# A change to a kernel

A Trainium2 kernel in Tile. Each change is traced through the code before it is run; then its result is given, and at the end why.

## The inputs

From the reference program:

~~~python
D_MODEL = 1024
BATCH = 1
SEQ = 256
DEPTH = 1
MOBA_HEADS = 8
MOBA_HEAD_DIM = 64
MOBA_WIDTH = MOBA_HEADS * MOBA_HEAD_DIM
MOBA_BLOCK = 256
MOBA_TOPK = 3
MOBA_Q_CHUNK = 16
ROPE_THETA = 10000.0
GLA_HEADS = 4
GLA_DK = D_MODEL // 4
GLA_DV = D_MODEL // 2
GLA_HEAD_K = GLA_DK // GLA_HEADS
GLA_HEAD_V = GLA_DV // GLA_HEADS
GLA_GATE_RANK = 16
GLA_GATE_NORM = 16.0
GLA_CHUNK = 64
N_BRANCH = 2
RMS_EPS = 1e-6
NEG_INF = -1e30
IN_SPLITS = (
    MOBA_WIDTH, MOBA_WIDTH, MOBA_WIDTH, MOBA_WIDTH,
    GLA_DK, GLA_DK, GLA_DV, GLA_DV,
    GLA_GATE_RANK,
    D_MODEL, D_MODEL,
)
N_IN = sum(IN_SPLITS)
kernel_name = "hybrid_moba_gla_gated_merge"
_drawn_inputs = setup_inputs
def setup_inputs(seed: int = 0) -> dict:
    key = jax.random.key(seed)
    ks = jax.random.split(key, 11)
    nrm = jax.random.normal
    return {
        "x": nrm(ks[0], (BATCH, SEQ, D_MODEL), jnp.float32),
        "norm_in_g": 1.0 + 0.01 * nrm(ks[1], (DEPTH, D_MODEL), jnp.float32),
        "w_in": nrm(ks[2], (DEPTH, D_MODEL, N_IN), jnp.float32) * D_MODEL ** -0.5,
        "b_merge": 0.01 * nrm(ks[3], (DEPTH, N_BRANCH, D_MODEL), jnp.float32),
        "w_gla_fg2": nrm(ks[4], (DEPTH, GLA_GATE_RANK, GLA_DK), jnp.float32) * GLA_GATE_RANK ** -0.5,
        "b_gla_fg": 0.1 * nrm(ks[5], (DEPTH, GLA_DK), jnp.float32),
        "gla_norm_g": 1.0 + 0.01 * nrm(ks[6], (DEPTH, GLA_HEAD_V), jnp.float32),
        "w_proj_a": nrm(ks[7], (DEPTH, MOBA_WIDTH, D_MODEL), jnp.float32) * MOBA_WIDTH ** -0.5,
        "w_proj_b": nrm(ks[8], (DEPTH, GLA_DV, D_MODEL), jnp.float32) * GLA_DV ** -0.5,
        "w_out": nrm(ks[9], (DEPTH, D_MODEL, D_MODEL), jnp.float32) * D_MODEL ** -0.5,
        "norm_f_g": 1.0 + 0.01 * nrm(ks[10], (D_MODEL,), jnp.float32),
    }
def setup_inputs(seed=0):
    import zlib
    import numpy as np
    out = dict(_drawn_inputs(seed))
    spreads = {}
    factors = {'norm_in_g': 8.0,
     'b_merge': 43.487,
     'b_gla_fg': 4.095,
     'gla_norm_g': 60.027,
     'norm_f_g': 34.052}
    for name, (base, spread) in spreads.items():
        noise = np.random.default_rng([zlib.crc32(name.encode()), seed]).standard_normal(out[name].shape)
        drawn = base * np.exp(spread * noise) if base else spread * noise
        out[name] = __import__('jax').numpy.asarray(drawn.astype(out[name].dtype))
    for name, factor in factors.items():
        out[name] = (out[name] * factor).astype(out[name].dtype)
    return out
~~~

## The kernel

This version passes the check below. Parts that the changes do not touch are left out, as marked.

~~~python
from contextlib import ExitStack
import numpy as np
import concourse.bass as bass
import concourse.tile as tile
from concourse import mybir
from concourse.masks import make_identity
from concourse._compat import with_exitstack
F32 = mybir.dt.float32
F32R = mybir.dt.float32r
BF16 = mybir.dt.bfloat16
I32 = mybir.dt.int32
AF = mybir.ActivationFunctionType
OP = mybir.AluOpType
AX = mybir.AxisListType
PSUM = bass.MemoryType.PSUM
P = 128
S = 256
NT = S // P
D = 1024
KD = D // P
H = 8
DH = 64
# ... lines 23 to 25 left out
CH = 64
NC = S // CH
LEVELS = (32, 16, 8, 4, 2, 1)
NL = len(LEVELS)
# ... lines 30 to 32 left out
C_GQ, C_GV, C_GG, C_FG, C_GA, C_GB = 2048, 2560, 3072, 3584, 3600, 4624
RANK = 16
def constants():
    half = DH // 2
    inv = (1.0 / (10000.0 ** (np.arange(half, dtype=np.float32) / np.float32(half)))).astype(np.float32)
    ang = np.arange(S, dtype=np.float32)[:, None] * inv[None, :]
    cos, sin = np.cos(ang).astype(np.float32), np.sin(ang).astype(np.float32)
    rope = np.concatenate([cos, cos, -sin, sin], axis=1)
    i = np.arange(P)
    causal = np.zeros((P, 2 * P), np.float32)
    causal[:, P:] = np.where(i[None, :] <= i[:, None], 0.0, NEG)
    t = np.arange(CH)
    w = np.zeros((CH, NL + 2, CH), np.float32)
    masks = np.zeros((CH, NL + 1, CH), np.int32)
    for n, step in enumerate(LEVELS):
        ref = (t // (2 * step)) * 2 * step + step - 1
        upper = t % (2 * step) >= step
        q = (t[:, None] > ref[None, :]) & (t[:, None] <= t[None, :])
        k = (t[:, None] > t[None, :]) & (t[:, None] <= ref[None, :])
        w[:, n] = np.where(upper[None, :], q, k)
        same = (t[:, None] // (2 * step)) == (t[None, :] // (2 * step))
        masks[:, n] = same & ~upper[:, None] & upper[None, :]
    w[:, NL] = t[:, None] <= t[None, :]
    w[:, NL + 1] = t[:, None] > t[None, :]
    masks[:, NL] = np.eye(CH)
    w = w.reshape(CH, -1)
    masks = masks.reshape(CH, -1)
    return {
        "rope": rope,
        "causal": causal,
        "sums": np.concatenate([w, w]),
        "masks": np.concatenate([masks, masks]),
    }
@with_exitstack
def layer(ctx, tc, x, norm_in_g, w_in, b_merge, w_fg2, b_fg, gla_g, w_pa, w_pb, w_out, norm_f_g,
          rope, causal, sums, masks, out):
    nc = tc.nc
    one = ctx.enter_context(tc.tile_pool(name="one", bufs=1))
    ring = ctx.enter_context(tc.tile_pool(name="ring", bufs=4))
    work = ctx.enter_context(tc.tile_pool(name="work", bufs=2))
    psum = ctx.enter_context(tc.tile_pool(name="psum", bufs=4, space=PSUM))
    ctx.enter_context(tc.manual_schedule())
    clock = [0.0]
    def mm(out, lhsT, rhs, start, stop):
        nc.tensor.matmul(out, lhsT, rhs, start=start, stop=stop)
        n = out.free_size() / 2400
        clock[0] += n if rhs.dtype == F32R else 4 * n
    def transpose(out, in_, identity):
        nc.tensor.transpose(out, in_, identity)
        clock[0] += 0.11
    def f32(ap):
        return ap.bitcast(F32)
    def flat(ap):
        return ap.rearrange("p a b -> p (a b)")
    def bank(name, tag="acc", bufs=4):
        return psum.tile([P, 512], F32, name=name, tag=tag, bufs=bufs)
    def small(name):
        return bank(name, "small", 3)
    chunks = []
    groups = []
    def group(kind, name, src, c0, n, nk, step=2):
        ids = []
        if kind == "F":
            parts = [(c0 + p, 256, k0, 4) for p in range(0, n, 256) for k0 in range(0, nk, 4)]
        else:
            parts = [(c0, n, k0, step) for k0 in range(0, nk, step)]
        for c, w, k0, k in parts:
            ids.append(len(chunks))
            chunks.append(dict(src=src, c0=c, n=w, k0=k0, nk=k))
        groups.append(dict(kind=kind, name=name, ids=ids, nk=nk))
    group("K", "mg", w_in, C_MG, 512, KD, 1)
    group("G", "gg", w_in, C_GG, 528, KD)
    group("F", "gqk", w_in, C_GQ, 512, KD)
    group("T", "mq", w_in, C_MQ, 512, KD)
    group("T", "mk", w_in, C_MK, 512, KD)
    group("T", "mv", w_in, C_MV, 512, KD)
    group("T", "gv", w_in, C_GV, 512, KD)
    for n, c in (("ga", C_GA), ("gb", C_GB)):
        for h in range(2):
            group("F", f"{n}{h}", w_in, c + h * 512, 512, KD)
# ... lines 113 to 128 stand in the diff
                c["src"][c["k0"] * P:(c["k0"] + c["nk"]) * P, c["c0"]:c["c0"] + c["n"]].rearrange(
                    "(k p) n -> p k n", p=P),
            )
            loaded[0] += 1
    def split_to(n):
# ... lines 134 to 166 stand in the diff
        (fgw[RANK:RANK + 1, :], b_fg),
# ... lines 168 to 174 stand in the diff
    ones = one.tile([P, P], F32, name="ones")
    nc.vector.memset(ones, 1.0)
    mhalf = one.tile([P, 4], F32, name="mhalf")
    nc.vector.memset(mhalf, -0.5)
    start = one.tile([P, 1], F32, name="start")
    nc.scalar.activation(start, mhalf[:, :1], AF.Sigmoid)
# ... lines 181 to 208 stand in the diff
    junk = one.tile([P, D], F32, name="junk", tag="m0")
    def squares(half):
        cs = slice(half * 512, half * 512 + 512)
        for t in range(NT):
            nc.scalar.activation(junk[:, :512], xt[:, t, cs], AF.Square, accum_out=ss[:, t, half:half + 1])
    def rms():
        nc.vector.tensor_add(rs, ss[:, :, 0], ss[:, :, 1])
        nc.vector.tensor_scalar(rs, rs, 1.0 / D, EPS, op0=OP.mult, op1=OP.add)
        nc.gpsimd.tensor_tensor(rs, rs, mhalf[:, :NT], op=OP.pow)
    def rms_rows():
        r = bank("r")
        for t in range(NT):
            diag = work.tile([P, P], F32, name="diag")
# ... lines 222 to 228 stand in the diff
    mgz = one.tile([P, HP, S], F32, name="mgz")
    ggz = one.tile([P, NT, 512], F32, name="ggz")
    gqT = one.tile([P, 2, S], F32, name="gqT")
    gkT = one.tile([P, 2, S], F32, name="gkT")
    oah = one.tile([P, HP, S], F32R, name="oah")
    oal = one.tile([P, HP, S], F32R, name="oal")
    obh = one.tile([P, GH, S], F32R, name="obh")
    obl = one.tile([P, GH, S], F32R, name="obl")
    qT = one.tile([P, HP, S], F32, name="qT")
    kT = one.tile([P, HP, S], F32, name="kT")
# ... lines 239 to 256 stand in the diff
            yield 0
    halves64 = [slice(0, 64), slice(64, 128)]
    def gla():
        yield from until("gg")
        yield 1.5
        tr = small("gft")
        for t in range(NT):
            transpose(tr[:RANK, t * P:(t + 1) * P], gfs[:, t, :], ident)
        nc.scalar.copy(gfT[:RANK, :], tr[:RANK, :S])
        yield 1.5
# ... lines 267 to 292 stand in the diff
        def halves(ap, n, which):
            return ap.rearrange("p g (b h j) -> p g b h j", h=2, j=n)[:, :, :, which, :]
        def factors(l):
            n = LEVELS[l]
            for ct in range(2):
                for which, src in ((0, k4), (1, q4)):
                    e = halves(ex[ct][:, :, l, :], n, which)
                    nc.vector.tensor_mul(e, e, halves(src[:, ct], n, which))
        order = [(t, ct) for t in range(NT) for ct in range(2)]
        ATr = AT.rearrange("p r t a s -> p r (t a) s")
        for l in range(NL):
            factors(l)
            yield 1
        last = NL * CH + CH - 1
        for ct in range(2):
            nc.vector.tensor_mul(KS[:, ct], ex[ct][:, :, NL + 1, :], k4[:, ct])
            nc.vector.tensor_mul(QP[:, ct], ex[ct][:, :, NL, :], q4[:, ct])
            nc.vector.tensor_scalar(K128[:, ct, :CH], KS[:, ct, 0, :], EX[ct][:, 1, last:last + 1], None, op0=OP.mult)
            nc.vector.tensor_scalar(Q128[:, ct, CH:], QP[:, ct, 3, :], EX[ct][:, 2, last:last + 1], None, op0=OP.mult)
# ... lines 312 to 341 stand in the diff
            nc.scalar.copy(ATf[64:, r, :, CH:], ATr[64:, r])
        yield 2
        a = [small(f"c{r}")[:, :256].rearrange("p (g t) -> p g t", t=P) for r in range(2)]
# ... lines 345 to 350 stand in the diff
        yield 3
        for t in range(NT):
            o = small("o")
            for h in range(GH):
                oo = o[:, h * P:(h + 1) * P]
                if t:
                    mm(oo, AT2[:, h % 2, h // 2, :], vals["GV"][:, 0, h * P:(h + 1) * P], start=True, stop=False)
                mm(oo, ATf[:, h % 2, t * 2 + h // 2, :], vals["GV"][:, t, h * P:(h + 1) * P], start=(t == 0), stop=True)
# ... lines 359 to 377 stand in the diff
        ready.add("ob")
    rotated = {}
    pvs = {}
    def rotary(name, dst):
        yield from until(name)
        yield 6
        for pair in range(2):
            tr = small("qk")
            for i in range(2):
# ... lines 387 to 421 stand in the diff
        pv = pvs[pair][rows, (h % 4 // 2) * S:(h % 4 // 2) * S + S]
        vs = slice(h * DH, (h + 1) * DH)
        mm(pv, vals["V"][:, 0, vs], pts[:, :S], start=True, stop=False)
        mm(pv[:, P:], vals["V"][:, 1, vs], pts[:, S:], start=False, stop=True)
# ... lines 426 to 435 stand in the diff
        for h in range(H):
            start_side(head(h))
# ... lines 438 to 443 stand in the diff
    def tick():
        for s in list(sides):
            if s[1] <= clock[0]:
                try:
                    s[1] = next(s[0]) + clock[0]
                except StopIteration:
                    sides.remove(s)
    def wait_for(*names):
        while not all(n in ready for n in names):
            clock[0] += 0.5
            tick()
    start_side(gla())
    start_side(rotary("mq", qT))
    start_side(rotary("mk", kT))
    start_side(attention())
    def after_rows(name, ps):
        if name == "gg":
            for t in range(NT):
                nc.vector.tensor_scalar(gfs[:, t, :], ps[t, 1][:, 248:264], rs[:, t:t + 1], None, op0=OP.mult)
            for t in range(NT):
                for b, n in ((0, 264), (1, 248)):
                    sgm = work.tile([P, 512], F32, name="sgm", tag="t512", bufs=4)
                    nc.scalar.activation(sgm[:, :n], ps[t, b][:, :n], AF.Sigmoid, scale=rs[:, t:t + 1])
                    nc.vector.scalar_tensor_tensor(ggz[:, t, b * 264:b * 264 + n], ps[t, b][:, :n], rs[:, t:t + 1],
                                                   sgm[:, :n], op0=OP.mult, op1=OP.mult)
                z = ggz[:, t, :].rearrange("p (h e) -> p h e", h=GH)
                nc.gpsimd.tensor_mul(z, z, ggb[:, None, :].to_broadcast([P, GH, GDV]))
        elif name in ("mq", "mk"):
            r = one.tile([P, NT, 512], F32, name="rot" + name, tag="V" if name == "mq" else "GV")
            rotated[name] = r
            for t in range(NT):
                b = work.tile([P, 512], F32, name="rotb", tag="t512", bufs=4)
                p4 = ps[t].rearrange("p (h a d) -> p h a d", a=2, d=32)
                b4 = b.rearrange("p (h a d) -> p h a d", a=2, d=32)
                r3 = r[:, t, :].rearrange("p (h d) -> p h d", d=64)
                cos = flat(ropet[:, t, 0:2, :])
                nc.vector.tensor_mul(r3, ps[t].rearrange("p (h d) -> p h d", d=64),
                                     cos[:, None, :].to_broadcast([P, H, 64]))
                for a in range(2):
                    nc.vector.tensor_mul(b4[:, :, a, :], p4[:, :, 1 - a, :],
                                         ropet[:, t, 2 + a:3 + a, :].to_broadcast([P, H, 32]))
                nc.gpsimd.tensor_add(r[:, t, :], r[:, t, :], b)
        elif name in ("mv", "gv"):
            if name == "mv":
                wait_for("mqT", "mkT")
            v = one.tile([P, NT, 512], F32, name=name, tag="V" if name == "mv" else "GV")
            vals["V" if name == "mv" else "GV"] = v
            for t in range(NT):
                nc.scalar.activation(v[:, t, :], ps[t], AF.Copy, scale=rs[:, t:t + 1])
        ready.add(name)
    rB2 = rB[:, None, :].to_broadcast([P, 2, S])
    def after_bank(name, b, ps):
        p2 = ps.rearrange("p (a s) -> p a s", s=S)
        if name == "gqk":
            nc.vector.scalar_tensor_tensor((gqT, gkT)[b], p2, (0.125, 1.0)[b], rB2, op0=OP.mult, op1=OP.mult)
        elif name[:2] in ("ga", "gb"):
            br = name[:2] == "gb"
# ... lines 501 to 509 stand in the diff
            nc.vector.tensor_mul(s, ps, s)
        elif name[:2] == "pb":
            d = int(name[2]) * 4 + b * 2
            def cut(ap):
                return flat(ap[:, d:d + 2, :])
            m = work.tile([P, 512], F32, name="m", tag="t512", bufs=4)
            nc.vector.tensor_mul(m, ps, cut(sg["gb"]))
            nc.vector.tensor_add(m, m, cut(sg["ga"]))
            nc.scalar.copy(cut(merged[0]), m)
            nc.vector.tensor_sub(cut(merged[1]), m, f32(cut(merged[0])))
    def three(o, ah, al, bh, bl, first, last):
        mm(o, ah, bh, start=first, stop=False)
        mm(o, ah, bl, start=False, stop=False)
        mm(o, al, bh, start=False, stop=last)
    for g in groups:
        ids, name = g["ids"], g["name"]
        if g["kind"] == "K":
            ps = [small(f"{name}{f}") for f in range(3)] + [bank(f"{name}3", "side", 1)]
# ... lines 528 to 542 stand in the diff
                    three(ps[f][:, :S], c["hi"][:, 0, fs], c["lo"][:, 0, fs], xh[:, k, :], xl[:, k, :],
                          k == 0, k == KD - 1)
            for f in range(4):
                nc.vector.tensor_mul(mgz[:, f, :], ps[f][:, :S], rB)
            sgm = one.tile([P, HP, S], F32, name="mgs", tag="m0")
            nc.scalar.activation(sgm, mgz, AF.Sigmoid)
            nc.gpsimd.tensor_mul(mgz, mgz, sgm)
            nc.vector.tensor_copy(sumsr, sumsf)
            for t in range(NT):
                r = flat(ropet[:, t])
                nc.vector.tensor_scalar(r, r, rs[:, t:t + 1], None, op0=OP.mult)
        elif g["kind"] == "G":
            ps = {(t, b): bank(f"{name}{t}{b}") for t in range(NT) for b in range(2)}
            for i in ids:
                prefetch(i)
                c = chunks[i]
                for kk in range(c["nk"]):
                    k = c["k0"] + kk
                    for t in range(NT):
                        ts = slice(t * P, (t + 1) * P)
                        for b in range(2):
                            bs = slice(b * 264, (b + 1) * 264)
                            three(ps[t, b][:, :264], xh[:, k, ts], xl[:, k, ts], c["hi"][:, kk, bs],
                                  c["lo"][:, kk, bs], k == 0, k == KD - 1)
                    tick()
            after_rows(name, ps)
        elif g["kind"] == "T":
            ps = [bank(f"{name}{t}") for t in range(NT)]
            for i in ids:
                prefetch(i)
                c = chunks[i]
                for kk in range(c["nk"]):
                    k = c["k0"] + kk
                    for t in range(NT):
                        ts = slice(t * P, (t + 1) * P)
                        three(ps[t], xh[:, k, ts], xl[:, k, ts], c["hi"][:, kk, :], c["lo"][:, kk, :],
                              k == 0, k == KD - 1)
                        tick()
            after_rows(name, ps)
        elif g["kind"] == "F":
            src = {"pa": (oah, oal), "pb": (obh, obl)}.get(name[:2], (xh, xl))
            if name == "ga0":
                sg["ga"] = one.tile([P, KD, S], F32, name="sa", tag="m0")
# ... lines 586 to 593 stand in the diff
            nk = g["nk"]
# ... lines 595 to 603 stand in the diff
                        c = chunks[i + k // 4]
                        three(o, c["hi"][:, k % 4, fs], c["lo"][:, k % 4, fs], src[0][:, k, :], src[1][:, k, :],
                              k == 0, k == nk - 1)
                        if k % 2 == 1:
# ... lines 608 to 631 stand in the diff
            ns = slice(n * 512, (n + 1) * 512)
            nc.vector.tensor_add(y[:, t, ns], po[t, n], xt[:, t, ns])
            nc.scalar.activation(junk[:, ns], y[:, t, ns], AF.Square, accum_out=fss[:, t, n:n + 1])
        nc.vector.tensor_add(frs[:, t:t + 1], fss[:, t, 0:1], fss[:, t, 1:2])
        nc.vector.tensor_scalar(frs[:, t:t + 1], frs[:, t:t + 1], 1.0 / D, EPS, op0=OP.mult, op1=OP.add)
        nc.gpsimd.tensor_tensor(frs[:, t:t + 1], frs[:, t:t + 1], mhalf[:, :1], op=OP.pow)
        for n in range(2):
            ns = slice(n * 512, (n + 1) * 512)
            nc.vector.scalar_tensor_tensor(y[:, t, ns], y[:, t, ns], frs[:, t:t + 1], nfb[:, ns],
                                           op0=OP.mult, op1=OP.mult)
            nc.sync.dma_start(out[t * P:(t + 1) * P, ns], y[:, t, ns])
_INS = ["x", "norm_in_g", "w_in", "b_merge", "w_gla_fg2", "b_gla_fg", "gla_norm_g", "w_proj_a", "w_proj_b",
        "w_out", "norm_f_g"]
_ROWS = ("b_gla_fg", "gla_norm_g", "norm_f_g")
def kernel(**inputs):
    import concourse.bacc as _bacc
    from concourse.bass_utils import run_bass_kernel_spmd as _run
    nc = _bacc.Bacc("TRN2", target_bir_lowering=False, num_devices=1)
    arrays, args = {}, []
    def given(name, a):
        arrays[f"in_{name}_dram"] = a
        args.append(nc.dram_tensor(f"in_{name}_dram", a.shape, mybir.dt.from_np(a.dtype), kind="ExternalInput").ap())
    for name in _INS:
        a = np.ascontiguousarray(inputs[name])
        if name == "norm_f_g":
            a = a[None]
        elif name not in _ROWS:
            a = a[0]
        given(name, np.ascontiguousarray(a))
    for name, a in constants().items():
        given(name, np.ascontiguousarray(a))
    args.append(nc.dram_tensor("out_0_dram", (S, D), F32, kind="ExternalOutput").ap())
    with tile.TileContext(nc) as tc:
        layer(tc, *args)
    r = _run(nc, [arrays], core_ids=[0])
    return r.results[0]["out_0_dram"].reshape(1, S, D)
~~~

## The check

Each version is built for the chip and then run in the instruction-level simulator with its race detector on. The run must end, and the outputs must be finite and agree with the reference within bounds. A version can fail by a data race, a semaphore race, a deadlock, NaN or inf, wrong values, a read of memory that it has not written, or a refusal by the build. The simulator fills memory that was never written with NaN and refuses most reads of bytes that still belong to an earlier tile. Tile gives a tile its slot at its first write; tiles of one tag take their slots in the order in which the code first writes them, while other ready work may be reordered; a deadlock over slots is found when the kernel is built.

## Change 1, to the kernel above

~~~diff
--- before.py
+++ after.py
@@ -113,16 +113,21 @@
     for h in range(2):
         group("F", f"pa{h}", w_pa, h * 512, 512, 4)
         group("F", f"pb{h}", w_pb, h * 512, 512, 4)
-    for h in range(2):
-        group("O", f"o{h}", w_out, h * 512, 512, KD)
+    oids = {}
+    for half in range(2):
+        for n in range(2):
+            for k in range(4 * half, 4 * half + 4, 2):
+                oids[n, k // 2] = len(chunks)
+                chunks.append(dict(src=w_out, c0=n * 512, n=512, k0=k, nk=2))
     WMAX = 1056
+    RAW, SPLIT = 5, 5
     loaded = [0]
     done = [0]
     def load_to(n):
         while loaded[0] < min(len(chunks), n):
             c = chunks[loaded[0]]
             size = c["nk"] * c["n"]
-            raw = ring.tile([P, WMAX], F32, name="raw", bufs=6)
+            raw = ring.tile([P, WMAX], F32, name="raw", bufs=RAW)
             c["raw"] = raw[:, :size]
             nc.sync.dma_start(
                 c["raw"].rearrange("p (k n) -> p k n", n=c["n"]),
@@ -134,33 +139,33 @@
         while done[0] < min(len(chunks), n):
             c = chunks[done[0]]
             size = c["nk"] * c["n"]
-            hi = ring.tile([P, WMAX], F32R, name="hi", bufs=4)
-            lo = ring.tile([P, WMAX], F32R, name="lo", bufs=4)
+            hi = ring.tile([P, WMAX], F32R, name="hi", bufs=SPLIT)
+            lo = ring.tile([P, WMAX], F32R, name="lo", bufs=SPLIT)
             nc.scalar.copy(hi[:, :size], c["raw"])
             nc.vector.tensor_sub(lo[:, :size], c["raw"], f32(hi[:, :size]))
             c["hi"] = hi[:, :size].rearrange("p (k n) -> p k n", n=c["n"])
             c["lo"] = lo[:, :size].rearrange("p (k n) -> p k n", n=c["n"])
             done[0] += 1
     def prefetch(i):
-        load_to(i + 5)
-        split_to(i + 3)
+        load_to(i + RAW)
+        split_to(i + SPLIT - 1)
     xt = one.tile([P, NT, D], F32, name="xt")
     xr = x.rearrange("(t p) d -> p t d", p=P)
-    vrow = one.tile([32, P], F32, name="vrow")
-    nc.scalar.dma_start(vrow[0:8, :], norm_in_g.rearrange("(k p) -> k p", p=P))
+    grow = one.tile([8, P], F32, name="grow")
+    brow = one.tile([16, P], F32, name="brow")
+    nc.scalar.dma_start(grow, norm_in_g.rearrange("(k p) -> k p", p=P))
     nc.sync.dma_start(xt[:, :, :512], xr[:, :, :512])
-    nc.scalar.dma_start(vrow[8:24, :], b_merge.rearrange("n (k p) -> (n k) p", p=P))
     load_to(2)
     nc.sync.dma_start(xt[:, :, 512:], xr[:, :, 512:])
-    load_to(6)
+    load_to(RAW)
     ropet = one.tile([P, NT, 4, 32], F32, name="ropet")
     causalt = one.tile([P, 2 * P], F32, name="causalt")
     sumsf = work.tile([P, 512], F32, name="sumsf", tag="t512", bufs=4)
     masksb = one.tile([P, NL + 1, CH], I32, name="masksb")
     fgw = one.tile([32, 256], F32, name="fgw")
     ggb = one.tile([P, GDV], F32, name="ggb")
-    nfb = one.tile([P, D], F32, name="nfb")
     small_loads = [
+        (brow, b_merge.rearrange("n (k p) -> (n k) p", p=P)),
         (ropet.rearrange("p t a b -> p t (a b)"), rope.rearrange("(t p) c -> p t c", p=P)),
         (ggb, gla_g.to_broadcast([P, GDV])),
         (fgw[0:RANK, :], w_fg2),
@@ -168,7 +173,6 @@
         (sumsf, sums),
         (flat(masksb), masks),
         (causalt, causal),
-        (nfb, norm_f_g.to_broadcast([P, D])),
     ]
     zero = one.tile([P, 512], BF16, name="zero")
     nc.vector.memset(zero, 0.0)
@@ -181,28 +185,29 @@
     ident = one.tile([P, P], F32, name="ident")
     make_identity(nc, ident)
     idle = small("idle")
-    for _ in range(8):
-        nc.tensor.matmul(idle, zero[:, :P], zero, start=True, stop=True)
+    def warm(n):
+        for _ in range(n):
+            nc.tensor.matmul(idle, zero[:, :P], zero, start=True, stop=True)
+    warm(8)
     xh = one.tile([P, KD, S], F32R, name="xh", tag="xh")
     xl = one.tile([P, KD, S], F32R, name="xl", tag="xl")
     vecs = one.tile([P, 24], F32, name="vecs")
-    vp = bank("vp")
-    transpose(vp[:, :24], vrow[:24, :], ident[:24, :24])
-    nc.vector.tensor_copy(vecs, vp[:, :24])
+    def vectors(rows, r0, n):
+        vp = bank("vp")
+        transpose(vp[:, :n], rows, ident[:n, :n])
+        nc.vector.tensor_copy(vecs[:, r0:r0 + n], vp[:, :n])
     def x_part(half):
-        for q in range(2 * half, 2 * half + 2):
-            xp = bank(f"xp{q}").rearrange("p (k s) -> p k s", s=S)
-            for kk in range(2):
-                for t in range(NT):
-                    k = 2 * q + kk
-                    transpose(xp[:, kk, t * P:(t + 1) * P], xt[:, t, k * P:(k + 1) * P], ident)
-            for kk in range(2):
-                k = 2 * q + kk
-                nc.scalar.activation(xh[:, k, :], xp[:, kk, :], AF.Copy, scale=vecs[:, k:k + 1])
-                nc.vector.scalar_tensor_tensor(xl[:, k, :], xp[:, kk, :], vecs[:, k:k + 1], f32(xh[:, k, :]),
-                                               op0=OP.mult, op1=OP.subtract)
-            if half == 0:
-                split_to(q + 1)
+        k0 = 4 * half
+        xp = [bank(f"xp{half}{b}").rearrange("p (k s) -> p k s", s=S) for b in range(2)]
+        for k in range(4):
+            for t in range(NT):
+                transpose(xp[k % 2][:, k // 2, t * P:(t + 1) * P], xt[:, t, (k0 + k) * P:(k0 + k + 1) * P], ident)
+        for k in range(4):
+            src, g = xp[k % 2][:, k // 2, :], vecs[:, k0 + k:k0 + k + 1]
+            nc.scalar.activation(xh[:, k0 + k, :], src, AF.Copy, scale=g)
+            nc.vector.scalar_tensor_tensor(xl[:, k0 + k, :], src, g, f32(xh[:, k0 + k, :]),
+                                           op0=OP.mult, op1=OP.subtract)
+            yield
     ss = one.tile([P, NT, 2], F32, name="ss")
     rs = one.tile([P, NT], F32, name="rs")
     rB = one.tile([P, S], F32, name="rB")
@@ -222,7 +227,12 @@
             nc.vector.tensor_scalar(diag, ident, rs[:, t:t + 1], None, op0=OP.mult)
             mm(r[:, t * P:(t + 1) * P], ones, diag, start=True, stop=True)
         nc.scalar.copy(rB, r[:, :S])
-    x_part(0)
+    vectors(grow, 0, 8)
+    squares(0)
+    for k, _ in enumerate(x_part(0)):
+        split_to(k + 1)
+        if k == 0:
+            warm(4)
     vals = {}
     sg = {}
     merged = []
@@ -239,18 +249,16 @@
     gfs = one.tile([P, NT, RANK], F32, name="gfs")
     gfT = one.tile([32, S], F32, name="gfT")
     sumsr = one.tile([P, 512], F32R, name="sumsr")
-    gs = one.tile([P, 2, NT, 256], F32R, name="gs")
+    gs = one.tile([P, 2, NT, 256], F32R, name="gs", tag="gs")
     EX = [one.tile([P, NC, 512], F32, name=f"EX{ct}", tag=f"EX{ct}") for ct in range(2)]
     KS = one.tile([P, 2, NC, CH], F32, name="KS")
     QP = one.tile([P, 2, NC, CH], F32, name="QP")
     K128 = one.tile([P, 2, P], F32, name="K128")
     Q128 = one.tile([P, 2, P], F32, name="Q128")
     AT = one.tile([P, 2, NT, 2, CH], F32, name="AT")
-    ATf = one.tile([P, 2, NT * 2, P], F32, name="ATf")
     AT2 = one.tile([P, 2, 2, P], F32, name="AT2")
     nc.gpsimd.memset(gfT, 1.0)
     nc.gpsimd.memset(AT, 0.0)
-    nc.gpsimd.memset(ATf, 0.0)
     ready = set()
     def until(*names):
         while not all(n in ready for n in names):
@@ -267,26 +275,32 @@
         fg = small("fg").rearrange("p (t c) -> p t c", t=NT)
         for t in range(NT):
             mm(fg[:, t, :], gfT[:RANK + 1, t * P:(t + 1) * P], fgw[:RANK + 1, :], start=True, stop=True)
-        a = work.tile([P, NT, 256], F32, name="fa", tag="t512", bufs=4)
-        g = work.tile([P, NT, 256], F32, name="fgg", tag="t512", bufs=4)
+        yield 0.8
+        a = work.tile([P, NT, 256], F32, name="fa", bufs=1)
+        g = work.tile([P, NT, 256], F32, name="fgg", bufs=1)
         nc.vector.tensor_scalar(g, fg, 0.0, None, op0=OP.min)
         nc.vector.scalar_tensor_tensor(a, g, 2.0, fg, op0=OP.mult, op1=OP.subtract)
+        yield 2.0
         nc.scalar.activation(a, a, AF.Exp)
         nc.scalar.activation(a, a, AF.Ln, bias=1.0)
+        yield 4.5
         nc.vector.tensor_sub(g, g, a)
         for r in range(2):
             rr, oo = halves64[r], halves64[1 - r]
             nc.vector.tensor_copy(gs[rr, r], g[rr])
             nc.vector.tensor_sub(gs[oo, r], g[rr], f32(gs[rr, r]))
-        yield 11
+        yield 4.5
         for ct in range(2):
             for c in range(NC):
                 e = small("e")
                 mm(e, gs[:, c % 2, c // 2, ct * P:(ct + 1) * P], sumsr, start=True, stop=True)
+                yield 0.6
                 nc.scalar.activation(EX[ct][:, c, :], e, AF.Exp, scale=1.0 / 16)
-                yield 0.9
+                yield 0.6
+        ATf = one.tile([P, 2, NT * 2, P], F32, name="ATf", tag="gs")
+        nc.gpsimd.memset(ATf, 0.0)
         yield from until("gqk")
-        yield 2
+        yield 1.5
         ex = [e.rearrange("p c (l t) -> p c l t", l=NL + 2) for e in EX]
         q4 = gqT.rearrange("p a (c t) -> p a c t", t=CH)
         k4 = gkT.rearrange("p a (c t) -> p a c t", t=CH)
@@ -312,30 +326,29 @@
         nc.gpsimd.tensor_copy(K128[:, :, CH:], KS[:, :, 1, :])
         nc.gpsimd.tensor_copy(Q128[:, :, :CH], QP[:, :, 2, :])
         yield 1
-        for l0 in range(0, NL + 1, 2):
-            ls = range(l0, min(l0 + 2, NL + 1))
-            a = [small(f"a{r}").rearrange("p (l g t) -> p l g t", l=2, t=CH) for r in range(2)]
-            for l in ls:
-                for g, (t, ct) in enumerate(order):
-                    for par in range(2):
-                        c = 2 * t + par
-                        for r in range(2):
-                            rows = halves64[r]
-                            if l < NL:
-                                lhs = rhs = ex[ct][rows, c, l, :]
-                            else:
-                                lhs, rhs = gkT[rows, ct, c * CH:(c + 1) * CH], gqT[rows, ct, c * CH:(c + 1) * CH]
-                            mm(a[r][halves64[par], l - l0, g, :], lhs, rhs, start=True, stop=True)
-                for r in range(2):
-                    nc.vector.copy_predicated(ATr[:, r], masksb[:, l:l + 1, :].to_broadcast([P, 4, CH]),
-                                              a[r][:, l - l0])
-                yield 1
+        for l in range(NL + 1):
+            a = [small(f"a{r}")[:, :256].rearrange("p (g t) -> p g t", t=CH) for r in range(2)]
+            for g, (t, ct) in enumerate(order):
+                for par in range(2):
+                    c = 2 * t + par
+                    for r in range(2):
+                        rows = halves64[r]
+                        if l < NL:
+                            lhs = rhs = ex[ct][rows, c, l, :]
+                        else:
+                            lhs, rhs = gkT[rows, ct, c * CH:(c + 1) * CH], gqT[rows, ct, c * CH:(c + 1) * CH]
+                        mm(a[r][halves64[par], g, :], lhs, rhs, start=True, stop=True)
+            yield 0.6
+            for r in range(2):
+                nc.vector.copy_predicated(ATr[:, r], masksb[:, l:l + 1, :].to_broadcast([P, 4, CH]), a[r])
+            yield 1
         ready.add("levels")
         a = [small(f"b{r}")[:64, :256].rearrange("p (g t) -> p g t", t=CH) for r in range(2)]
         for g, (t, ct) in enumerate(order):
             for r in range(2):
                 mm(a[r][:, g, :], KS[halves64[r], ct, 2 * t, :], QP[halves64[r], ct, 2 * t + 1, :],
                    start=True, stop=True)
+        yield 1
         for r in range(2):
             nc.scalar.copy(ATf[:64, r, :, CH:], a[r])
             nc.scalar.copy(ATf[:64, r, :, :CH], ATr[:64, r])
@@ -345,6 +358,7 @@
         for ct in range(2):
             for r in range(2):
                 mm(a[r][:, ct, :], K128[halves64[r], ct, :], Q128[halves64[r], ct, :], start=True, stop=True)
+        yield 0.8
         for r in range(2):
             nc.scalar.copy(AT2[:, r], a[r])
         yield from until("gv")
@@ -359,19 +373,23 @@
             sq = work.tile([P, 512], F32, name="sq", tag="t512", bufs=4)
             s4 = work.tile([P, 4], F32, name="s4")
             ob = work.tile([P, 512], F32, name="ob")
+            yield 0.7
             nc.scalar.activation(sq, o, AF.Square)
+            yield 0.8
             nc.vector.tensor_reduce(s4, sq.rearrange("p (h e) -> p h e", h=GH), axis=AX.X, op=OP.add)
             nc.vector.tensor_scalar(s4, s4, 1.0 / GDV, EPS, op0=OP.mult, op1=OP.add)
             nc.gpsimd.tensor_tensor(s4, s4, mhalf, op=OP.pow)
+            yield 2.5
             for h in range(GH):
                 hs = slice(h * P, (h + 1) * P)
                 nc.vector.scalar_tensor_tensor(ob[:, hs], o[:, hs], s4[:, h:h + 1], ggz[:, t, hs],
                                                op0=OP.mult, op1=OP.mult)
-            yield 7
+            yield 2
             tr = small("tr")
             for h in range(GH):
                 transpose(tr[:, h * P:(h + 1) * P], ob[:, h * P:(h + 1) * P], ident)
             tr = tr.rearrange("p (h t) -> p h t", t=P)
+            yield 0.7
             nc.scalar.copy(obh[:, :, t * P:(t + 1) * P], tr)
             nc.vector.tensor_sub(obl[:, :, t * P:(t + 1) * P], tr, f32(obh[:, :, t * P:(t + 1) * P]))
             yield 1
@@ -387,35 +405,40 @@
                 hp = 2 * pair + i
                 for t in range(NT):
                     transpose(tr[:, i * S + t * P:i * S + (t + 1) * P], rotated[name][:, t, hp * P:(hp + 1) * P], ident)
+            yield 0.7
             nc.scalar.copy(flat(dst[:, 2 * pair:2 * pair + 2, :]), tr)
-            yield 1
+            yield 0.7
         ready.add(name + "T")
     def head(h):
         rows, hp = halves64[h % 2], h // 2
         sc = small("sc")
         mm(sc[:, :P], qT[rows, hp, :P], kT[rows, hp, :P], start=True, stop=True)
         mm(sc[:, P:P + S], qT[rows, hp, P:], kT[rows, hp, :], start=True, stop=True)
-        sm = work.tile([P, 384], F32, name="sm", bufs=4)
+        sm = work.tile([P, 384], F32, name="sm", bufs=3)
         mx = work.tile([P, 2], F32, name="mx", bufs=4)
         den = work.tile([P, 2], F32, name="den", bufs=4)
         parts = ((slice(0, P), causalt[:, P:]), (slice(P, 3 * P), causalt))
+        yield 0.7
         for t, (cs, mask) in enumerate(parts):
             nc.vector.tensor_tensor_reduce(sm[:, cs], sc[:, cs], mask, 1.0, -3e38, op0=OP.add,
                                            op1=OP.max, accum_out=mx[:, t:t + 1])
         nc.vector.tensor_scalar(mx, mx, -0.125, None, op0=OP.mult)
+        yield 1.2
         for t, (cs, mask) in enumerate(parts):
             nc.scalar.activation(sm[:, cs], sm[:, cs], AF.Exp, bias=mx[:, t:t + 1], scale=0.125,
                                  accum_out=den[:, t:t + 1])
+        yield 1.5
         nc.vector.reciprocal(den, den)
         for t, (cs, mask) in enumerate(parts):
             nc.vector.tensor_scalar(sm[:, cs], sm[:, cs], den[:, t:t + 1], None, op0=OP.mult)
-        yield 6
+        yield 1.2
         pt = small("pt")
         for j in range(3):
             transpose(pt[:, j * P:(j + 1) * P], sm[:, j * P:(j + 1) * P], ident)
         pts = work.tile([P, 384], F32, name="pts", bufs=3)
+        yield 0.6
         nc.scalar.copy(pts, pt[:, :384])
-        yield 2.5
+        yield 0.8
         pair = h // 4
         if h % 4 == 0:
             pvs[pair] = bank("pv", "side", 1)
@@ -426,10 +449,20 @@
         if h % 4 == 3:
             hs = slice(2 * pair, 2 * pair + 2)
             oa = work.tile([P, 512], F32, name="oa", tag="t512", bufs=4)
+            yield 0.8
             nc.vector.tensor_mul(oa, pvs[pair], flat(mgz[:, hs, :]))
+            yield 1
             nc.scalar.copy(flat(oah[:, hs, :]), oa)
+            yield 0.8
             nc.vector.tensor_sub(flat(oal[:, hs, :]), oa, f32(flat(oah[:, hs, :])))
             ready.add(f"oa{pair}")
+    def gates(s, d, v):
+        yield 1
+        yield from until("oa")
+        for i in range(2):
+            nc.scalar.activation(s[:, d + i, :], s[:, d + i, :], AF.Sigmoid, bias=vecs[:, v + i:v + i + 1])
+            yield 0.3
+        gated[0] += 1
     def attention():
         yield from until("mqT", "mkT", "mv")
         yield 1
@@ -438,6 +471,7 @@
             yield 2.6
         yield from until("oa0", "oa1")
         ready.add("oa")
+    gated = [0]
     sides = []
     def start_side(gen):
         sides.append([gen, 0.0])
@@ -501,9 +535,7 @@
             d = int(name[2]) * 4 + b * 2
             s = sg[name[:2]]
             nc.vector.tensor_mul(s[:, d:d + 2, :], p2, rB2)
-            for i in range(2):
-                v = 8 + 8 * br + d + i
-                nc.scalar.activation(s[:, d + i, :], s[:, d + i, :], AF.Sigmoid, bias=vecs[:, v:v + 1])
+            start_side(gates(s, d, 8 + 8 * br + d))
         elif name[:2] == "pa":
             d = int(name[2]) * 4 + b * 2
             s = flat(sg["ga"][:, d:d + 2, :])
@@ -528,15 +560,19 @@
             for i in ids:
                 c = chunks[i]
                 k = c["k0"]
-                if k == 2:
-                    x_part(1)
-                    squares(0)
-                load_to(i + 5)
-                split_to(i + 3)
+                load_to(i + RAW)
                 nc.sync.dma_start(*small_loads[k])
-                if k == 4:
+                if k == 0:
+                    parts = x_part(1)
+                if k < 4:
+                    next(parts)
+                split_to(i + 5)
+                if k == 0:
                     squares(1)
+                if k == 3:
                     rms()
+                    vectors(brow, 8, 16)
+                if k == 6:
                     rms_rows()
                 for f in range(4):
                     fs = slice(f * P, (f + 1) * P)
@@ -586,8 +622,13 @@
             if name == "gb0":
                 wait_for("levels")
                 sg["gb"] = one.tile([P, KD, S], F32, name="sb", tag="EX0")
+                nfb = one.tile([P, D], F32, name="nfb", tag="EX1")
+                nc.sync.dma_start(nfb, norm_f_g.to_broadcast([P, D]))
             if name == "pa0":
                 wait_for("oa")
+                while gated[0] < 8:
+                    clock[0] += 0.5
+                    tick()
             if name == "pb0":
                 wait_for("ob")
                 merged.extend(one.tile([P, KD, S], F32R, name=n, tag=t) for n, t in (("mh", "xh"), ("ml", "xl")))
@@ -595,9 +636,11 @@
             per = nk // 4
             for b in range(len(ids) // per):
                 i = ids[b * per]
-                prefetch(i + per - 1)
                 ps = bank(name)
+                if name == "gqk":
+                    ps = small(name)
                 for j in range(2):
+                    prefetch(i + (j if per == 2 else 0))
                     o = ps[:, j * S:(j + 1) * S]
                     fs = slice(j * P, (j + 1) * P)
                     for k in range(nk):
@@ -608,24 +651,23 @@
                             tick()
                 after_bank(name, b, ps)
             ready.add(name)
-    oids = [i for g in groups if g["kind"] == "O" for i in g["ids"]]
     po = {}
     y = one.tile([P, NT, D], F32, name="y", tag="m0")
-    junk = one.tile([P, D], F32, name="junk2", tag="EX1")
+    junk = one.tile([P, D], F32, name="junk2", tag="EX0")
     fss = one.tile([P, NT, 2], F32, name="fss")
     frs = one.tile([P, NT], F32, name="frs")
     def out_mm(t, n, half):
         for k in range(4 * half, 4 * half + 4):
-            c = chunks[oids[4 * n + k // 2]]
+            c = chunks[oids[n, k // 2]]
             ts = slice(t * P, (t + 1) * P)
             three(po[t, n], merged[0][:, k, ts], merged[1][:, k, ts], c["hi"][:, k % 2, :], c["lo"][:, k % 2, :],
                   k == 0, k == KD - 1)
-    load_to(len(chunks))
-    split_to(len(chunks))
     for n in range(2):
+        prefetch(oids[n, 0])
         for t in range(NT):
             po[t, n] = bank(f"po{t}{n}")
             out_mm(t, n, 0)
+    prefetch(len(chunks))
     for t in range(NT):
         for n in range(2):
             out_mm(t, n, 1)
~~~

### Trace

1. The hunks in order.
- `oids` replaces the "O" groups: eight w_out chunks, half-major. `RAW, SPLIT = 5, 5`: raw 6→5, hi and lo 4→5.
- `prefetch` now loads to i+5 and splits to i+4.
- `vrow` becomes `grow` and `brow`; `nfb` leaves the early loads.
- `warm`, `vectors` and a generator `x_part` appear.
- `gs` gains a tag that `ATf` shares; `fa` and `fgg` leave t512.
- Yields fall between PSUM writes and reads in `gla`, `rotary` and `head`; a level takes its own bank pair.
- `sm` goes 4→3; `gates` becomes a side with a counter.
- The K loop is reordered; `nfb` takes EX1 and `junk2` takes EX0.
- gqk uses small banks; prefetch runs per j; the tail follows the new chunk order.

2. Space. Raw −4224, hi and lo +8448, vrow split +512, nfb −4096, ATf −4096, fa and fgg +4096, sm −1536. The net is −896 bytes a partition. PSUM stays at 4 + 3 + 1 = 8 banks.

3. Does the ring overwrite a live chunk? In the K loop, i=0 loads 0..4 and splits 0..4. At i=1, raw 5 takes slot 0, already split, and hi 5 takes slot 0, whose matmuls were issued at i=0. At i=7 the split reaches chunk 11. For T and G, `prefetch(i)` splits up to i+3, which replaces i−2. For F with per=2, j=0 splits up to i+3, and j=1 calls `prefetch(i+1)`, so chunk i+4 replaces i−1. Chunks i and i+1, which both j read, remain among the five. With per=1 the second call adds nothing. Closed.

4. Tail, with o the first w_out chunk: (0,0)=o, (0,1)=o+1, (1,0)=o+2, (1,1)=o+3, (0,2)=o+4, up to (1,3)=o+7. `prefetch(o)` splits to o+3. n=0 reads o and o+1. `prefetch(o+2)` splits to o+5; o+5 replaces o, whose reads are issued. The final prefetch brings o+6 and o+7, replacing o+1 and o+2, also read. The second half reads o+4..o+7, all resident. The indices match k//2.

5. Start. `vectors(grow, 0, 8)` fills vecs 0..7 before `x_part(0)` scales by them. x_part puts k in bank k%2, column k//2, so each [P,2,256] bank is filled. It yields four times; `next(parts)` at k=0..3 therefore fills xh 4..7 before k=4 multiplies them. ACT and DVE both read one xp bank, which the Trainium skill's PSUM page calls a collision if simultaneous; Tile orders same-bank accesses of two engines.

6. Does `small_loads[k]` stay in range? Removing nfb and adding brow leaves eight for k=0..7. brow loads at k=0, and `vectors(brow, 8, 16)` runs at k=3. rope, sums and masks arrive before their uses after the loop. `squares(0)` precedes the loop, `squares(1)` is at k=0, `rms` at 3 and `rms_rows` at 6, so ss, rs and rB are written in order. warm(4) on `idle` precedes mg0..2; mg2 reuses its slot after it.

7. Shared tags. ATf: 2·4·128·4 = 4096 bytes, equal to gs. Its memset follows the eight EX matmuls that read gs, and every ATf copy comes later in the same generator. nfb in EX1: the load follows `wait_for("levels")`, and after that point gla reads KS, QP, K128, Q128, AT and ATf, not ex. junk2 in EX0 follows the last `cut(sg["gb"])`. y in m0 follows the last `cut(sg["ga"])`.

8. `gates`. Eight banks (ga0, ga1, gb0, gb1, two each) start eight sides; each adds one to `gated[0]`. pa0 ticks until 8, so the sigmoids on sg are traced before pa and pb read it. The gates wait for "oa", which attention sets and which needs nothing from gates. The columns 8+8·br+d+i are unchanged, and their bias is written at k=3.

9. Levels. a[r] is [P,4,64] in its own bank; par 0 and 1 fill both halves and g all four columns, so `copy_predicated` reads only written bytes. The two row tiles r=0 and r=1 write separate banks, as the skill's PSUM page requires.

10. Do the yields deadlock the three small banks? A fourth write makes PE wait for a reader traced later. That alone is not a cycle, since the reader sits on DVE or ACT. A cycle can form if a DVE or ACT instruction between them waits for a PE instruction behind the blocked one. One rotary and a level pair make three.

11. Heads beside levels. gla spends about 27 clock units between gg and the end of the EX loop, and gqk lasts about 10, so levels can run while heads start. A pair a0, a1 lives 0.6; sc lives 0.7; pt lives 0.6. Demand can reach four. PE then stalls until `copy_predicated`, the sc reduction or the pt copy, traced one or two ticks later. What stands before them? The head's exp and normalise depend on older work. `split_to` needs chunks i−2 or i−1, whose matmuls precede the stall. Only `after_bank` of ga (a DVE multiply waiting for main matmuls) or `after_rows` of gv could close a cycle, and only if the stall falls in the last tick or so of a bank with no release in that tick. In each tick older sides run first, which favours the release. The exact tick alignment cannot be settled by hand; the possibility stays open.

12. Other slots over yields. sm lives from the reduction to the pt transposes, three steps; head n's transposes are traced before head n+3's reduction, so three slots suffice. oa and sq are first written after their yields, and at most one of each is live among four t512 slots. pv of pair 1 follows pair 0's multiply, 0.8 after head 3's pv and ahead of head 4 in the list.

13. The forecast. Values, indices, space and tag reuse all close. The riskiest new access is the small-bank write of pt or sc while a level pair is held; its readers sit on DVE or ACT a tick or two later, which normally lets PE proceed. A deadlock remains the leading alternative, dependent on tick alignment. A pass is expected.

Verdict before the run: it passes the check (chance of passing: 66 in 100).

### Result

The version deadlocked.

~~~text
DeadlockException: Deadlock detected!
Tile raw_1535 (needed by I-1536, InstDMACopy from kernel.py::132) is waiting for a slot of tag 'raw' (without tag= or offset=, a tile's tag is its name) of pool 'ring' (bufs=5); all of that tag's slots are held by raw_1160, raw_1252, raw_1352, raw_1436, raw_1487.
Tile sm_1203 (needed by I-1237, InstCustomDveAnt from kernel.py::423) is waiting for a slot of tag 'sm' (without tag= or offset=, a tile's tag is its name) of pool 'work' (bufs=3); all of that tag's slots are held by sm_1097, sm_1120, sm_1157.
Tile pt_1227 (needed by I-1228, InstMatmult from kernel.py::81) is waiting for a slot of tag 'small' of pool 'psum' (bufs=3); all of that tag's slots are held by a0_1209, a1_1210, sc_1200.
If the tiles on a line above must be live at the same time, raise bufs= for their tag or give some of them another tag.
  line 706, in kernel: with tile.TileContext(nc) as tc:
~~~

## Trying a fix

The three small banks belong to a0_1209, a1_1210 and sc_1200. I-1228, the first pt transpose of an older head, waits for a bank. On DVE, I-1237 is the reduction that would release sc_1200, but its sm_1203 waits behind sm_1097, sm_1120 and sm_1157. The oldest, sm_1097, is released by the pt transposes, so the wait closes. The pair's `copy_predicated`, after `yield 0.6`, comes behind I-1237. The raw line is backlog. Step 12 took trace order as enough; the change's `bufs=3` for sm set the fault off. A repair can let I-1237 run before those transposes: a fourth sm slot. It costs 1536 bytes against 896 saved, so AT2 shares sumsr's 2048 bytes. mx and den already have four slots; pts is released one step later and keeps three.

~~~diff
--- before.py
+++ after.py
@@ -257,5 +257,5 @@
     Q128 = one.tile([P, 2, P], F32, name="Q128")
     AT = one.tile([P, 2, NT, 2, CH], F32, name="AT")
-    AT2 = one.tile([P, 2, 2, P], F32, name="AT2")
+    AT2 = one.tile([P, 2, 2, P], F32, name="AT2", tag="sumsr")
     nc.gpsimd.memset(gfT, 1.0)
     nc.gpsimd.memset(AT, 0.0)
@@ -415,5 +415,5 @@
         mm(sc[:, :P], qT[rows, hp, :P], kT[rows, hp, :P], start=True, stop=True)
         mm(sc[:, P:P + S], qT[rows, hp, P:], kT[rows, hp, :], start=True, stop=True)
-        sm = work.tile([P, 384], F32, name="sm", bufs=3)
+        sm = work.tile([P, 384], F32, name="sm", bufs=4)
         mx = work.tile([P, 2], F32, name="mx", bufs=4)
         den = work.tile([P, 2], F32, name="den", bufs=4)
~~~

I-1237 gets a fourth slot, reads sc_1200 and frees its bank, so the transposes and then `copy_predicated` can run. AT2 is first written after the EX matmuls, the last readers of sumsr, and both take 2048 bytes; the total falls to 1408 below the passing kernel. The remaining risk is another meeting of four small banks later, around `o` and the heads, or at a bank border, which this fault may have hidden. Chance of passing: 77 in 100.

The patched version passed the check.

The pass confirms that the wait closed through `sm`, and that the build accepts AT2 in the slot of sumsr; the patched version was not run on a chip, and neither hunk was tested alone. It cures the fault and gives up only the change's saving on `sm` and separate space for AT2. That I-1228 belongs to the head of `sm_1097` is likely, not printed. Demand for four `small` banks remains unguarded.

## Why change 1 failed

A reader frees a PSUM bank only once its own output has a slot, and that slot's release must not wait for a bank that only this reader, or work behind it, can free. The rule comes from the engine order that `tc.manual_schedule()` fixes in this kernel and from Tile's slots. Before the change, `sm` had four slots, and no yield stood between a level's matmuls and `copy_predicated` or between `sc` and its reduction, so a held bank's reader followed its writes closely.

On a chip. The build stops while the instructions are being ordered, so no program exists and nothing reaches a chip.

The trace in hindsight. Step 11 went wrong: "Only `after_bank` of ga ... or `after_rows` of gv could close a cycle". It treated the reader of `sc` as always able to run. The reduction writes `sm[:, cs]`, so that reader itself needs a slot.

Step 12 closed `sm` apart, with "so three slots suffice". The trace order that it relied on agrees with the ids, but order in the trace frees nothing while the transposes wait for a `small` bank. Step 10's test looked at what stands between the blocked write and the reader, not at the reader itself, and step 11 never applied it to `sm`.

The printed `head` showed it: `sc` is written, then `yield 0.7`, then the first write of `sm`, while `pt` takes the same tag as `sc`. Step 11 did see that demand can reach four banks. Step 13 repeated the error with "which normally lets PE proceed". The stall through ga or gv that step 11 named is not in the message, and the patched version built without it.

To carry over. When yields put time between a bank's write and its reader, or when the `bufs` of a tag that such a reader writes shrinks, follow the two tags together: ask whether the reader that frees one needs a slot of the other, whose release waits behind the blocked write.
